# A change to a kernel

A Trainium2 kernel in Tile. Each change is traced through the code before it is run; then its result is given, and at the end why.

## The inputs

From the reference program:

~~~python
D_MODEL = 1024
BATCH = 1
SEQ = 512
DEPTH = 2
N_MIXERS = 4
RMS_EPS = 1e-6
LN_EPS = 1e-5
SSD_EXPAND = 2
SSD_D_INNER = SSD_EXPAND * D_MODEL
SSD_HEAD_DIM = 64
SSD_N_HEADS = SSD_D_INNER // SSD_HEAD_DIM
SSD_N_GROUPS = 8
SSD_HEADS_PER_GROUP = SSD_N_HEADS // SSD_N_GROUPS
SSD_D_STATE = 128
SSD_CONV = 4
SSD_CHUNK = 128
SSD_BC_DIM = SSD_N_GROUPS * SSD_D_STATE
SSD_CONV_DIM = SSD_D_INNER + 2 * SSD_BC_DIM
SSD_IN_DIM = SSD_D_INNER + SSD_CONV_DIM + SSD_N_HEADS
CONF_WIDTH = D_MODEL
CONF_KERNEL = 31
LRU_WIDTH = 1280
LRU_BLOCK = 256
LRU_N_BLOCKS = LRU_WIDTH // LRU_BLOCK
LRU_CONV = 4
LRU_C = 8.0
SGU_CHUNK = 128
SGU_FFN = 4 * D_MODEL
SGU_HALF = SGU_FFN // 2
SGU_GROUPS = 8
SGU_GROUP_DIM = SGU_HALF // SGU_GROUPS
FFN_HIDDEN = 2816
FFN_CONV = 3
_first_inputs = first_inputs
_narrow_inputs = first_inputs
DEPTH_2 = 1
MEM_LEN = 256
MLA_HEADS = 8
QK_NOPE = 64
QK_ROPE = 32
V_HEAD = 64
Q_LORA = 256
KV_LORA = 256
ROPE_THETA = 10000.0
Q_BLOCK = 128
S5_GROUP_CH = 16
def setup_inputs(seed=0):
    out = dict(first_inputs(seed))
    for name, value in second_inputs(seed + 1).items():
        if name != "x":
            out[name + "_2"] = value
    return out
def setup_inputs(seed=0):
    import zlib
    import numpy as np
    out = dict(_drawn_inputs(seed))
    spreads = {}
    factors = {}
    for name, (base, spread) in spreads.items():
        noise = np.random.default_rng([zlib.crc32(name.encode()), seed]).standard_normal(out[name].shape)
        drawn = base * np.exp(spread * noise) if base else spread * noise
        out[name] = __import__('jax').numpy.asarray(drawn.astype(out[name].dtype))
    for name, factor in factors.items():
        out[name] = (out[name] * factor).astype(out[name].dtype)
    return out
~~~

## The kernel

This version passes the check below. Parts that the changes do not touch are left out, as marked.

~~~python
from contextlib import ExitStack
import numpy as np
import concourse.bass as bass
import concourse.tile as tile
from concourse import mybir
from concourse._compat import with_exitstack
from concourse.masks import make_identity
F32 = mybir.dt.float32
F32R = mybir.dt.float32r
BF16 = mybir.dt.bfloat16
I32 = mybir.dt.int32
AF = mybir.ActivationFunctionType
# ... lines 13 to 16 left out
P = 128
S = 512
NT = S // P
D = 1024
KD = D // P
UNIT = 2048
# ... lines 23 to 26 left out
def tile_model(ctx: ExitStack, tc: tile.TileContext, a: dict, out: bass.AP, stop=None, start=None):
    nc = tc.nc
    V, A, G, T = nc.vector, nc.scalar, nc.gpsimd, nc.tensor
    const = ctx.enter_context(tc.tile_pool(name="const", bufs=1))
    misc = ctx.enter_context(tc.tile_pool(name="misc", bufs=2))
    pacc = ctx.enter_context(tc.tile_pool(name="pacc", bufs=4, space=PSUM))
    paux = ctx.enter_context(tc.tile_pool(name="paux", bufs=4, space=PSUM))
    dram = ctx.enter_context(tc.tile_pool(name="dram", bufs=1, space=DRAM))
    dense = ctx.enter_context(ExitStack())
    wp = dense.enter_context(tc.tile_pool(name="wp", bufs=3))
    xpool = dense.enter_context(tc.tile_pool(name="xpool", bufs=1))
    stream = dict(raw=(wp, 2), part=(wp, 2))
    def aux(shape, dt=F32):
        return paux.tile(shape, dt, name="aux", tag="aux")
    def bank():
        return pacc.tile([P, S], F32, name="ps", tag="acc")
    def copy(o, i):
        A.activation(out=o, in_=i, func=AF.Copy)
    ident = const.tile([P, P], F32, name="ident")
    make_identity(nc, ident)
    ones1 = const.tile([P, P], F32, name="ones1")
# ... lines 48 to 53 left out
    rms_eps, ln_eps, inv_d, inv_2048, inv_256 = (cols[:, i:i + 1] for i in range(5))
# ... lines 55 to 78 left out
    def load_vectors():
        with tc.tile_pool(name="vload", bufs=3) as vp:
            at, cuts = 0, [[] for _ in range(n_blk)]
# ... lines 82 to 98 left out
    def vcol(name, j=0):
        c = vec_at[name] + j
        return vtab[:, c:c + 1]
    def wunit(pieces, n):
# ... lines 103 to 106 left out
        hi = pp.tile([P, UNIT], F32R, name="hi", tag="hi", bufs=npt)
        lo = pp.tile([P, UNIT], F32R, name="lo", tag="lo", bufs=npt)
        copy(hi[:, :n], raw[:, :n])
        V.tensor_sub(lo[:, :n], raw[:, :n], hi[:, :n].bitcast(F32))
        return hi, lo
    def wcols(w, k0, kt, *spans):
        n = sum(s for _, s in spans)
        pieces, at = [], 0
        for c0, s in spans:
            src = w[k0:k0 + kt * P, c0:c0 + s].rearrange("(k p) c -> p k c", p=P)
            pieces.append((lambda t, at=at, s=s: t[:, :kt * n].rearrange("p (k c) -> p k c", k=kt)[:, :, at:at + s], src))
            at += s
        return [x[:, :kt * n].rearrange("p (k c) -> p k c", k=kt) for x in wunit(pieces, kt * n)]
    def mm3(ps, ah, al, bh, bl, start, stop):
        T.matmul(ps, lhsT=ah, rhs=bh, start=start, stop=False)
        T.matmul(ps, lhsT=ah, rhs=bl, start=False, stop=False)
        T.matmul(ps, lhsT=al, rhs=bh, start=False, stop=stop)
    def lin_t(w, kt, spans, bh, bl, n=S):
        hi, lo = wcols(w, 0, kt, *spans)
        res = []
        for m in range(0, sum(s for _, s in spans), P):
            ps = bank()
            mt = min(P, hi.shape[2] - m)
            for k in range(kt):
                mm3(ps[:mt, :n], hi[:, k, m:m + mt], lo[:, k, m:m + mt], bh[:, k, :], bl[:, k, :],
                    k == 0, k == kt - 1)
            res.append(ps)
        return res
# ... lines 135 to 145 stand in the diff
        V.reciprocal(r, r)
        return r
    def over_rows(r):
        dg = misc.tile([P, NT, P], F32, name="dg", tag="dg", bufs=1)
        V.tensor_mul(dg, ident[:, None, :].to_broadcast([P, NT, P]), r[:, :, None].to_broadcast([P, NT, P]))
        pb = aux([P, S])
        T.matmul(pb, lhsT=ones1, rhs=dg.rearrange("p a b -> p (a b)"), start=True, stop=True)
        rb = misc.tile([P, S], F32, name="rb", tag="rb", bufs=2)
        copy(rb, pb)
        return rb
    class Squares:
        def __init__(self):
            self.n = 0
            self.acc = misc.tile([P, S], F32, name="acc", tag="acc", bufs=2)
        def add(self, x):
            if self.n == 0:
                A.activation(out=self.acc, in_=x, func=AF.Square)
            else:
                sq = misc.tile([P, S], F32, name="sq", tag="sq", bufs=2)
                A.activation(out=sq, in_=x, func=AF.Square)
                V.tensor_add(self.acc, self.acc, sq)
            self.n += 1
    def scaled_split(xh, xl, x, g):
        A.activation(out=xh, in_=x, func=AF.Copy, scale=g)
        V.scalar_tensor_tensor(xl, in0=x, scalar=g, in1=xh.bitcast(F32), op0=ALU.mult, op1=ALU.subtract)
    xh = xpool.tile([P, KD, S], F32R, name="xh")
    xl = xpool.tile([P, KD, S], F32R, name="xl")
    def first_block(hp):
        h = hp.tile([P, KD, S], F32, name="h")
        class Rms:
            def __init__(self, g):
                self.g, self.sq = g, Squares()
# ... lines 178 to 185 stand in the diff
            nf = 22
            with tc.tile_pool(name="mid", bufs=1) as mp, tc.tile_pool(name="ffn", bufs=2) as fp:
                mh = mp.tile([P, 12, S], F32R, name="mh")
                ml = mp.tile([P, 12, S], F32R, name="ml")
                def conv(ps, j):
                    u = fp.tile([P, S], F32, name="u", tag="u", bufs=3)
                    V.tensor_mul(u, ps, rs)
                    y = fp.tile([P, S], F32, name="y", tag="y", bufs=4)
                    A.activation(out=y, in_=u, func=AF.Identity, bias=vcol(cb, j), scale=vcol(cw, 2 * 44 + j))
                    for d in (1, 2):
                        V.scalar_tensor_tensor(y[:, d:], in0=u[:, :S - d], scalar=vcol(cw, (2 - d) * 44 + j),
                                               in1=y[:, d:], op0=ALU.mult, op1=ALU.add)
                    return y
                for half, (m0, m1) in enumerate(((0, 12), (12, 22))):
                    nk = m1 - m0
                    for m in range(m0, m1, 2):
                        gate = []
                        for q, ps in enumerate(lin_t(up, KD, [(m * P, 2 * P)], xh, xl)):
                            y = conv(ps, m + q)
                            g = fp.tile([P, S], F32, name="g", tag="g", bufs=3)
                            A.activation(out=g, in_=y, func=AF.Silu)
                            gate.append(g)
                        for q, ps in enumerate(lin_t(up, KD, [((nf + m) * P, 2 * P)], xh, xl)):
                            y = conv(ps, nf + m + q)
                            V.tensor_mul(y, y, gate[q])
                            split(mh[:, m + q - m0, :], ml[:, m + q - m0, :], y)
                    for m in range(0, KD, 2):
                        pss = [bank(), bank()]
                        kt = nk // 2
                        for kq in range(2):
                            hi, lo = wcols(down, (m0 + kq * kt) * P, kt, (m * P, 2 * P))
                            for q in range(2):
                                for k in range(kt):
                                    kk = kq * kt + k
                                    mm3(pss[q], hi[:, k, q * P:(q + 1) * P], lo[:, k, q * P:(q + 1) * P],
                                        mh[:, kk, :], ml[:, kk, :], kk == 0, kk == nk - 1)
# ... lines 222 to 225 left out
        def ssd(rs, after):
            w = a["a_in_proj"][0]
            NG, NH = 8, 32
            y_d = dram.tile([16, P, S], F32, name="y_d")
            with ExitStack():
                with tc.tile_pool(name="ssdc", bufs=1) as cp, tc.tile_pool(name="ssd", bufs=2) as sp:
# ... lines 232 to 247 left out
                    with tc.tile_pool(name="ssdt", bufs=1) as tp:
                        hi, lo = wcols(w, 0, KD, (6144, NH))
# ... lines 250 to 252 left out
                        def t32(n):
                            return tp.tile([NH, S], F32, name=n)
# ... lines 255 to 274 left out
                        for c in range(NT):
                            last = acs[:, (c + 1) * P - 1:(c + 1) * P]
                            A.activation(out=de[:, c * P:(c + 1) * P], in_=acs[:, c * P:(c + 1) * P], func=AF.Exp,
                                         scale=-1.0, bias=last)
# ... lines 279 to 285 left out
                    def conv(ps, j, name):
# ... lines 287 to 289 left out
                        A.activation(out=o, in_=u, func=AF.Identity, bias=vcol("a_conv_b", j),
                                     scale=vcol("a_conv_w", 3 * 32 + j))
# ... lines 292 to 299 left out
                    for g in range(NG):
# ... lines 301 to 347 left out
                        for c in range(NT - 1):
                            up = aux([P, 4, 64])
# ... lines 350 to 358 left out
                        for q in range(2):
                            py = aux([P, S])
# ... lines 361 to 374 left out
                with tc.tile_pool(name="ymid", bufs=1) as mp:
# ... lines 376 to 399 left out
        def conformer(rs, after):
            with tc.tile_pool(name="conf", bufs=1) as cp:
                cc = cp.tile([P, KD, S], F32, name="cc")
                conformer_conv(rs, cc)
                conformer_out(cc, after)
        def conformer_conv(rs, cc):
            with tc.tile_pool(name="cft", bufs=2) as fp:
# ... lines 407 to 410 left out
                for m in range(0, KD, 2):
# ... lines 412 to 425 left out
                    for q in range(2):
# ... lines 427 to 439 left out
                        A.activation(out=c, in_=gg[:, j, 30:], func=AF.Identity, bias=vcol("b_dw_b", j),
                                     scale=vcol("b_dw_w", 30 * KD + j))
# ... lines 442 to 445 left out
        def conformer_out(cc, after):
            with tc.tile_pool(name="cout", bufs=1) as cp:
# ... lines 448 to 467 left out
        with tc.tile_pool(name="xload", bufs=4) as lp:
            xs = []
# ... lines 470 to 526 left out
    def layer_norm(x, g, b, sp, n=D):
# ... lines 528 to 534 left out
        A.activation(out=r, in_=mv[:, 1:2], func=AF.Sqrt, bias=ln_eps)
# ... lines 536 to 540 left out
    def turn_split(bh, bl, src, nt, k):
        pt = aux([P, nt, P])
        for t in range(nt):
            T.transpose(pt[:, t, :], src(t)[:, k * P:(k + 1) * P], ident)
        split(bh, bl, pt.rearrange("p a b -> p (a b)"))
    def sin_cos(sp, ang, cosv, sinv, shape, tag):
# ... lines 547 to 549 left out
        c1 = 6.28125
        c2 = float(np.float32(np.float64(int((two_pi - c1) * 2.0 ** 22)) / 2.0 ** 22))
        c3 = float(np.float32(two_pi - c1 - c2))
        V.tensor_scalar(k, ang, 1.0 / two_pi, None, op0=ALU.mult)
        V.tensor_scalar(k, k, magic, None, op0=ALU.add)
        V.tensor_scalar(k, k, magic, None, op0=ALU.subtract)
        for c in (c1, c2, c3):
            V.scalar_tensor_tensor(ang, in0=k, scalar=-c, in1=ang, op0=ALU.mult, op1=ALU.add)
        lim = 3.1415925
        V.tensor_scalar(ang, ang, lim, -lim, op0=ALU.min, op1=ALU.max)
        A.activation(out=sinv, in_=ang, func=AF.Sin)
        V.scalar_tensor_tensor(k, in0=ang, scalar=-1.0, in1=ang, op0=ALU.mult, op1=ALU.max)
        V.tensor_scalar(k, k, -1.0, float(np.pi / 2), op0=ALU.mult, op1=ALU.add)
        A.activation(out=cosv, in_=k, func=AF.Sin)
    def final_norm(h, r, x_d):
        rs = over_rows(r)
        with tc.tile_pool(name="xop", bufs=2) as sp:
            for k in range(KD):
                V.scalar_tensor_tensor(h[:, k, :], in0=h[:, k, :], scalar=vcol("norm_final", k), in1=rs,
                                       op0=ALU.mult, op1=ALU.mult)
            for t in range(NT):
                xo = sp.tile([P, D], F32, name="xo", tag="xo")
                for k4 in range(0, KD, 4):
                    pt = aux([P, 4, P])
                    for k in range(4):
                        T.transpose(pt[:, k, :], h[:, k4 + k, t * P:(t + 1) * P], ident)
# ... lines 576 to 619 stand in the diff
            hi, lo = wcols(w_in, 0, KD, (512, 32))
            ps = bank()
            for k in range(KD):
                mm3(ps[:32], hi[:, k, :], lo[:, k, :], xh[:, k, :], xl[:, k, :], k == 0, k == KD - 1)
            krt = sp.tile([32, S], F32, name="krt", tag="krt", bufs=1)
            V.tensor_mul(krt, ps[:32], rs[:32])
            posi = sp.tile([P, NT], I32, name="posi", tag="posi", bufs=1)
            nc.sync.dma_start(out=posi, in_=a["positions_2"][0].rearrange("(t p) -> p t", p=P))
# ... lines 628 to 634 left out
            V.tensor_mul(ang, pos[:, :, None].to_broadcast([P, NT, 16]), fr[:, None, :].to_broadcast([P, NT, 16]))
# ... lines 636 to 638 left out
            def rope(x, c, s, shape):
                x1, x2 = x[..., 0:16], x[..., 16:32]
                tt = [sp.tile(shape, F32, name=f"rt{i}", tag=f"rt{i}", bufs=1) for i in range(4)]
                for t, u, v in zip(tt, (x1, x2, x2, x1), (c, s, c, s)):
                    V.tensor_mul(t, u, v)
                V.tensor_sub(x1, tt[0], tt[1])
                V.tensor_add(x2, tt[2], tt[3])
            krn = sp.tile([P, NT, 32], F32, name="krn", bufs=1)
            pt = aux([P, NT, 32])
            for t in range(NT):
                T.transpose(pt[:, t, :], krt[:, t * P:(t + 1) * P], ident[:32, :32])
            V.tensor_copy(krn, pt)
            rope(krn, cosn, sinn, [P, NT, 16])
            for nm, c0, gn in (("q", 0, "q_norm_g_2"), ("kv", 256, "kv_norm_g_2")):
                fs = []
                for q, ps in enumerate(lin_t(w_in, KD, [(c0, 256)], xh, xl)):
# ... lines 655 to 663 left out
                if nm == "q":
                    hi, lo = wcols(a["w_uq_2"][0], 0, 2, (0, 768))
                    cuts = ((0, 384), (384, 384))
                else:
                    hi, lo = wcols(a["w_ukv_2"][0], 0, 2, (0, 1024))
                    cuts = ((0, 512), (512, 512))
                for t in range(NT):
# ... lines 671 to 684 left out
                    if nm == "q":
                        rope(xt[:, :, 64:96], *[x[:, t, None, :].to_broadcast([P, 8, 16]) for x in (cosn, sinn)], [P, 8, 16])
                    else:
                        V.tensor_copy(xt[:, :, 64:96], krn[:, t, None, :].to_broadcast([P, 8, 32]))
                    for h4 in (0, 4):
                        pt = aux([P, 4, P])
                        for j in range(4):
                            T.transpose(pt[:96, j, :], xt[:, h4 + j, :], ident)
                        xo = sp.tile([96, 4, P], F32, name="qko", tag="qko", bufs=2)
                        copy(xo, pt[:96])
                        dst = q_d if nm == "q" else k_d
                        nc.sync.dma_start(out=dst[h4:h4 + 4, :, tk].rearrange("h p t -> p h t"), in_=xo)
    def attend(sp, hd, po, q_d, k_d, vn, cmask):
        sc = 96 ** -0.5
        qt = sp.tile([96, S], F32, name="qt", tag="qt")
        kt = sp.tile([96, S], F32, name="kt", tag="kt")
        nc.sync.dma_start(out=qt, in_=q_d[hd])
        nc.sync.dma_start(out=kt, in_=k_d[hd])
        for i in range(NT):
            n = (i + 1) * P
            ps = aux([P, S])
            T.matmul(ps[:, :n], lhsT=qt[:, i * P:n], rhs=kt[:, :n], start=True, stop=True)
            V.tensor_add(ps[:, i * P:n], ps[:, i * P:n], cmask)
            mx = sp.tile([P, 4], F32, name="mx", tag="mx", bufs=4)
            V.reduce_max(mx[:, 0:1], ps[:, :n], axis=AX.X)
            V.tensor_scalar(mx[:, 1:2], mx[:, 0:1], -sc, None, op0=ALU.mult)
            pr = sp.tile([P, S], F32, name="pr", tag="pr")
            A.activation(out=pr[:, :n], in_=ps[:, :n], func=AF.Exp, bias=mx[:, 1:2], scale=sc, accum_out=mx[:, 2:3])
            V.reciprocal(mx[:, 3:4], mx[:, 2:3])
            V.tensor_scalar(pr[:, :n], pr[:, :n], mx[:, 3:4], None, op0=ALU.mult)
            pt = aux([P, S])
            for b in range(i + 1):
                T.transpose(pt[:, b * P:(b + 1) * P], pr[:, b * P:(b + 1) * P], ident)
            pp = sp.tile([P, S], F32, name="pp", tag="pp")
            copy(pp[:, :n], pt[:, :n])
            o0 = (hd % 2) * 64
# ... lines 721 to 741 stand in the diff
                    nc.sync.dma_start(out=t, in_=src)
                return t
            are = r16("are", a["s5_a_re_2"][0].rearrange("(q g) p -> q (g p)", g=2))
            aim = r16("aim", a["s5_a_im_2"][0].rearrange("(q g) p -> q (g p)", g=2))
            ldt = tp.tile([16, 2], F32, name="ldt")
            nc.sync.dma_start(out=ldt, in_=a["s5_log_dt_2"][0].rearrange("(q g) -> q g", g=2))
            A.activation(out=ldt, in_=ldt, func=AF.Exp)
            dtr, mag, th, cth, sth, t0, t1 = (r16(f"r{i}") for i in range(7))
            V.tensor_copy(dtr.rearrange("q (g p) -> q g p", g=2), ldt[:, :, None].to_broadcast([16, 2, 64]))
            V.tensor_mul(mag, are, dtr)
            A.activation(out=mag, in_=mag, func=AF.Exp)
            V.tensor_mul(th, aim, dtr)
            sin_cos(tp, th, cth, sth, [16, P], "s5sc")
            abr, abi, cfr, cfi = (r16(f"c{i}") for i in range(4))
            V.tensor_mul(abr, mag, cth)
            V.tensor_mul(abi, mag, sth)
            V.tensor_scalar(abr, abr, 1.0, None, op0=ALU.subtract)
            V.tensor_mul(t0, are, are)
            V.tensor_mul(t1, aim, aim)
            V.tensor_add(t0, t0, t1)
            V.reciprocal(t0, t0)
            V.tensor_mul(cfr, abr, are)
            V.tensor_mul(t1, abi, aim)
            V.tensor_add(cfr, cfr, t1)
            V.tensor_mul(cfr, cfr, t0)
            V.tensor_mul(cfi, abi, are)
            V.tensor_mul(t1, abr, aim)
            V.tensor_sub(cfi, cfi, t1)
            V.tensor_mul(cfi, cfi, t0)
# ... lines 771 to 777 stand in the diff
            tb = tp.tile([P, 16, 16], F32, name="tb")
            cr, ci = (stt[:, i, :, None].to_broadcast([P, 16, 16]) for i in range(2))
            V.tensor_mul(bb[:, 0], cr, braw[:, 0])
            V.tensor_mul(tb, ci, braw[:, 1])
            V.tensor_sub(bb[:, 0], bb[:, 0], tb)
# ... lines 783 to 886 stand in the diff
            mh = mp.tile([P, KD, S], F32R, name="mgh")
            ml = mp.tile([P, KD, S], F32R, name="mgl")
            for m in range(0, KD, 2):
                ya = lin_t(a["w_mla_o_2"][0], 4, [(m * P, 2 * P)], ath, atl)
                ym = []
                for q in range(2):
                    g1 = mp.tile([P, S], F32, name="g1", tag="g1", bufs=2)
                    nc.sync.dma_start(out=g1, in_=g_d[m + q])
# ... lines 895 to 900 left out
                yv = lin_t(a["w_s5_glu_2"][0], 4, [(m * P, 2 * P)], sh, sl)
                yg = lin_t(a["w_s5_glu_2"][0], 4, [(D + m * P, 2 * P)], sh, sl)
                for q in range(2):
                    g2 = mp.tile([P, S], F32, name="g2", tag="g2", bufs=2)
                    nc.sync.dma_start(out=g2, in_=g_d[8 + m + q])
                    u = mp.tile([P, S], F32, name="sgu", tag="sgu", bufs=2)
                    A.activation(out=u, in_=yg[q], func=AF.Sigmoid)
                    if stop in ("mla", "s5"):
                        V.tensor_mul(u, u, yv[q])
                        if stop == "s5":
                            dump_t(u, m + q)
                        continue
                    V.tensor_mul(u, u, g2)
                    V.tensor_mul(u, u, yv[q])
                    V.tensor_add(u, u, ym[q])
                    split(mh[:, m + q, :], ml[:, m + q, :], u)
            if stop in ("mla", "s5"):
                return
            for t in range(NT):
                nc.sync.dma_start(out=xn[:, t, :], in_=x_d[t])
            lin_n(a["w_out_2"][0], KD, mh, ml, lambda t, n0, ps: V.scalar_tensor_tensor(
                xn[:, t, n0:n0 + S], in0=xn[:, t, n0:n0 + S], scalar=ALPHA, in1=ps, op0=ALU.mult, op1=ALU.add))
    def lin_n(w, kt, bh, bl, done):
        for n0 in range(0, D, S):
            pss = [bank() for _ in range(NT)]
            for k0 in range(0, kt, 4):
                hi, lo = wcols(w, k0 * P, 4, (n0, S))
# ... lines 928 to 935 left out
        pt = aux([P, NT, P])
# ... lines 937 to 944 left out
    def cross_attention(xn):
        M = 2
        with ExitStack() as st:
            cp = st.enter_context(tc.tile_pool(name="xat", bufs=1))
# ... lines 949 to 964 left out
            vn = cp.tile([P, M, S], F32, name="xvn")
# ... lines 966 to 969 left out
            for k0 in (0, 4):
                hi, lo = wcols(wkv, k0 * P, 4, (S, S))
                for t in range(M):
                    for k in range(4):
                        kk = k0 + k
# ... lines 975 to 985 left out
            for hd in range(4):
# ... lines 987 to 1006 left out
                po = aux([P, S])
# ... lines 1008 to 1012 left out
    NE, CAP = 64, 104
    N_OVER = -(-S // CAP) - 1
    def moe(xn):
# ... lines 1016 to 1018 left out
        with ExitStack() as st:
            cp = st.enter_context(tc.tile_pool(name="moec", bufs=1, side="right"))
            stream["raw"] = (st.enter_context(tc.tile_pool(name="moer", bufs=1, side="right")), 4)
            with tc.tile_pool(name="route", bufs=1) as rp:
# ... lines 1023 to 1032 left out
            with tc.tile_pool(name="moew", bufs=2) as sp:
# ... lines 1034 to 1055 left out
                with tc.For_i(0, n, 1) as j:
# ... lines 1057 to 1065 left out
                    w1 = sp.tile([CAP, 1], F32, name="mw1", tag="mw1", bufs=1)
# ... lines 1067 to 1086 left out
        ps = lin_t(a["w_router_2"][0], KD, [(0, NE)], xh, xl)[0]
        lg = rp.tile([NE, S], F32, name="lg")
        copy(lg, ps[:NE])
        pt = aux([P, NT, NE])
# ... lines 1091 to 1093 left out
        A.activation(out=sc, in_=pt, func=AF.Sigmoid)
# ... lines 1095 to 1102 left out
        before = rp.tile([P, 8, 8], F32, name="before")
        G.affine_select(out=before, in_=ones1[:, 0:64].rearrange("p (i j) -> p i j", i=8), pattern=[[1, 8], [-1, 8]],
                        compare_op=ALU.is_gt, fill=0.0, base=0, channel_multiplier=0)
# ... lines 1106 to 1109 left out
        V.tensor_tensor(cmp_, gj, gi, op=ALU.is_gt)
        V.tensor_tensor(eq, gj, gi, op=ALU.is_equal)
# ... lines 1112 to 1114 left out
        V.reduce_sum(rank, cmp_, axis=AX.X)
        V.tensor_scalar(rank, rank, 3.5, None, op0=ALU.is_lt)
        V.tensor_scalar(rank, rank, 1.0, 1e30, op0=ALU.subtract, op1=ALU.mult)
# ... lines 1118 to 1125 left out
        V.tensor_tensor(mask, rest, sel, op=ALU.not_equal)
        V.tensor_mul(wm, sc, mask)
        ws = rp.tile([P, NT], F32, name="rws")
        V.reduce_sum(ws, wm, axis=AX.X)
        V.reciprocal(ws, ws)
        V.tensor_mul(wm, wm, ws[:, :, None].to_broadcast([P, NT, NE]))
        V.tensor_scalar(wm, wm, 2.5, None, op0=ALU.mult)
# ... lines 1133 to 1137 left out
        G.affine_select(out=ub, in_=ob, pattern=[[1, P]], compare_op=ALU.is_gt, fill=0.0, base=0, channel_multiplier=-1)
# ... lines 1139 to 1145 left out
        V.scalar_tensor_tensor(posm, in0=mask, scalar=-far, in1=pp, op0=ALU.mult, op1=ALU.add)
        V.tensor_scalar(posm, posm, far, None, op0=ALU.add)
        rr = cp.tile([P, NT, NE, 5], BF16, name="rr")
        pcol = rp.tile([P, 1], F32, name="pcol")
        G.iota(pcol, pattern=[[0, 1]], base=1, channel_multiplier=1, allow_small_or_imprecise_dtypes=True)
# ... lines 1151 to 1164 left out
        one = rp.tile([P, N_OVER * NE], F32, name="mone")
        V.memset(one, 1.0)
        cs = rp.tile([P, N_OVER * NE], F32, name="mcs")
        V.tensor_tensor_scan(cs, one, f1, 0.0, op0=ALU.mult, op1=ALU.add)
# ... lines 1169 to 1172 left out
        G.iota(ev, pattern=[[0, N_OVER], [1, NE]], base=0, channel_multiplier=0, allow_small_or_imprecise_dtypes=True)
        G.iota(bv, pattern=[[CAP, N_OVER], [0, NE]], base=CAP, channel_multiplier=0, allow_small_or_imprecise_dtypes=True)
        hit = rp.tile([P, N_OVER * NE], F32, name="mhit")
        V.scalar_tensor_tensor(hit, in0=cs, scalar=pcol, in1=f1, op0=ALU.is_equal, op1=ALU.mult)
# ... lines 1177 to 1194 left out
    G.iota(irow, pattern=[[1, P]], base=0, channel_multiplier=0, allow_small_or_imprecise_dtypes=True)
    pad = const.tile([P, 1], F32, name="pad")
    G.iota(pad, pattern=[[0, 1]], base=S + 1, channel_multiplier=1, allow_small_or_imprecise_dtypes=True)
# ... lines 1198 to 1218 left out
    def shared(sp, xn, acc_d):
# ... lines 1220 to 1223 left out
        for ps in lin_t(w, KD, [(0, 256)], xh, xl):
# ... lines 1225 to 1227 left out
        for q, ps in enumerate(lin_t(w, KD, [(256, 256)], xh, xl)):
            V.tensor_mul(gs[q], gs[q], ps)
            split(hh[:, q, :], hl[:, q, :], gs[q])
        hi, lo = wcols(a["w_sh_down_2"][0], 0, 2, (0, D))
# ... lines 1232 to 1244 left out
    class Expert:
        def __init__(self, sp, idx, wgt, wgu, wdn):
            self.sp, self.idx, self.wgt, self.wgu, self.wdn = sp, idx, wgt, wgu, wdn
# ... lines 1248 to 1262 left out
        def up(self):
            ps = bank()[:CAP]
            for k in range(KD):
                hi, lo = self.gu[k // 4]
                mm3(ps, self.gh[:, k, :], self.gl[:, k, :], hi[:, k % 4, :], lo[:, k % 4, :], k == 0, k == KD - 1)
            self.hx = self.sp.tile([CAP, 256], F32, name="hx", tag="hx", bufs=2)
            A.activation(out=self.hx, in_=ps[:, 0:256], func=AF.Silu)
            V.tensor_mul(self.hx, self.hx, ps[:, 256:512])
        def turn_mid(self):
            pt = aux([P, 2, CAP])
            for k in range(2):
                T.transpose(pt[:, k, :], self.hx[:, k * P:(k + 1) * P], ident[:CAP, :CAP])
            self.hh = self.sp.tile([P, 2, CAP], F32R, name="ehh", tag="ehh", bufs=2)
            self.hl = self.sp.tile([P, 2, CAP], F32R, name="ehl", tag="ehl", bufs=2)
            split(self.hh, self.hl, pt)
        def down(self, acc_d):
            hi, lo = self.dn
            y = self.sp.tile([CAP, D], F32, name="ey", tag="ey", bufs=2)
            for n0 in (0, S):
                ps = bank()[:CAP]
                for k in range(2):
                    mm3(ps, self.hh[:, k, :], self.hl[:, k, :], hi[:, k, n0:n0 + S], lo[:, k, n0:n0 + S], k == 0, k == 1)
                A.activation(out=y[:, n0:n0 + S], in_=ps, func=AF.Copy, scale=self.wgt)
            G.indirect_dma_start(out=acc_d, out_offset=IO(ap=self.idx, axis=0), in_=y, in_offset=None, compute_op=ALU.add)
    def moe_inputs(xn):
        for k in range(KD):
            turn_split(xh[:, k, :], xl[:, k, :], lambda t: xn[:, t, :], NT, k)
    if start == "moe":
        xn = dense.enter_context(tc.tile_pool(name="xnp", bufs=1)).tile([P, NT, D], F32, name="xn")
        for t in range(NT):
            nc.sync.dma_start(out=xn[:, t, :], in_=a["x"][0, t * P:(t + 1) * P, :])
        moe_inputs(xn)
        moe(xn)
        return
    x_d = dram.tile([NT, P, D], F32, name="x_d")
    g_d = dram.tile([16, P, S], F32, name="g_d")
    with tc.tile_pool(name="hp", bufs=1, side="right") as hp:
# ... lines 1300 to 1307 stand in the diff
        return
    with tc.tile_pool(name="ln", bufs=1) as lp:
        gb = [bcast_row(lp, a[n][0], D, n) for n in ("ln1_g_2", "ln1_b_2")]
        for t in range(NT):
            layer_norm(xn[:, t, :], *gb, lp)
    if stop == "x1":
        return dump_n(xn)
    for k in range(KD):
        turn_split(xh[:, k, :], xl[:, k, :], lambda t: xn[:, t, :], NT, k)
    cross_attention(xn)
    with tc.tile_pool(name="ln", bufs=1) as lp:
# ... lines 1319 to 1342 left out
~~~

## The check

Each version is built for the chip and then run in the instruction-level simulator with its race detector on. The run must end, and the outputs must be finite and agree with the reference within bounds. A version can fail by a data race, a semaphore race, a deadlock, NaN or inf, wrong values, a read of memory that it has not written, or a refusal by the build. The simulator fills memory that was never written with NaN and refuses most reads of bytes that still belong to an earlier tile. Tile gives a tile its slot at its first write; tiles of one tag take their slots in the order in which the code first writes them, while other ready work may be reordered; a deadlock over slots is found when the kernel is built. The race detector takes semaphore waits and drains, with what follows from them, as order. Queue order serves between TensorE's matmuls and transposes, except in the row-tile case below; on another engine it does not order a compute instruction's write after an earlier compute instruction's read, whatever the distance. It also counts as data races, when nothing orders them, two engines on one PSUM bank and 32-partition quadrant, reads included; two matmuls from different row tiles of one tiling mode into one bank and quadrant; and two Pool instructions in which different Q7 cores both read or both write the same 16 partitions, the cores being counted from each operand's start partition. A wait on an engine's compute instruction covers its earlier compute instructions. Most reads of SBUF or PSUM bytes last written under another tensor's name are refused, padding included.

## Change 1, to the kernel above

~~~diff
--- before.py
+++ after.py
@@ -135,11 +135,11 @@
     def split(xh, xl, x):
         copy(xh, x)
         V.tensor_sub(xl, x, xh.bitcast(F32))
-    def rstd_cols(tiles, inv, eps=None):
+    def rstd_cols(tiles, inv, eps=None, by4=False):
         pn = aux([P, NT])
         for t in range(NT):
             for i, x in enumerate(tiles):
-                T.matmul(pn[:, t:t + 1], lhsT=x[:, t * P:(t + 1) * P], rhs=inv, start=i == 0,
+                T.matmul(pn[:, t:t + 1], lhsT=x[:, t::NT] if by4 else x[:, t * P:(t + 1) * P], rhs=inv, start=i == 0,
                          stop=i == len(tiles) - 1)
         r = misc.tile([P, NT], F32, name="rn", tag="rn", bufs=4)
         A.activation(out=r, in_=pn, func=AF.Sqrt, bias=rms_eps if eps is None else eps)
@@ -178,8 +178,8 @@
             def add(self, k):
                 self.sq.add(h[:, k, :])
                 scaled_split(xh[:, k, :], xl[:, k, :], h[:, k, :], vcol(self.g, k))
-            def finish(self):
-                return rstd_cols([self.sq.acc], inv_d)
+            def finish(self, by4=False):
+                return rstd_cols([self.sq.acc], inv_d, by4=by4)
         def conv_ffn(i, rs, after):
             up, down = a["f_up_w"][i], a["f_down_w"][i]
             cw, cb = f"f_conv_w{i}", f"f_conv_b{i}"
@@ -576,44 +576,55 @@
                     copy(xo[:, k4 * P:(k4 + 4) * P], pt.rearrange("p a b -> p (a b)"))
                 nc.sync.dma_start(out=x_d[t], in_=xo)
         return rs
-    def hybrid(rs, g_d):
+    def hybrid(rs, r4, g_d):
         w_in = a["w_in_2"][0]
         q_d = dram.tile([8, 96, S], F32, name="q_d")
         k_d = dram.tile([8, 96, S], F32, name="k_d")
         with ExitStack() as st:
             s5 = st.enter_context(tc.tile_pool(name="s5", bufs=1))
-            ut = s5.tile([P, 4, S], F32, name="ut")
             vn = s5.tile([P, NT, 8, 64], F32, name="vn")
             cmask = s5.tile([P, P], F32, name="cmask")
             V.memset(cmask, 0.0)
             G.affine_select(out=cmask, in_=cmask, pattern=[[-1, P]], compare_op=ALU.is_ge, fill=-1e30, base=0,
                             channel_multiplier=1)
-            for m in range(0, 4, 2):
-                for q, ps in enumerate(lin_t(w_in, KD, [(544 + m * P, 2 * P)], xh, xl)):
-                    V.tensor_mul(ut[:, m + q, :], ps, rs)
-            s5t = s5_tables(s5)
+            ut = s5.tile([P, 16, P], F32, name="ut")
+            with tc.tile_pool(name="uin", bufs=1) as up:
+                u4 = up.tile([P, NT, S], F32, name="u4")
+                pss = [bank() for _ in range(NT)]
+                for k0 in (0, 4):
+                    hi, lo = wcols(w_in, k0 * P, 4, (544, S))
+                    for t in range(NT):
+                        for k in range(4):
+                            kk = k0 + k
+                            mm3(pss[t], xh[:, kk, t::NT], xl[:, kk, t::NT], hi[:, k, :], lo[:, k, :], kk == 0, kk == KD - 1)
+                for t in range(NT):
+                    A.activation(out=u4[:, t, :], in_=pss[t], func=AF.Copy, scale=r4[:, t:t + 1])
+                for b in range(4):
+                    pt = aux([P, 4, P])
+                    for j in range(4):
+                        q = 4 * b + j
+                        T.transpose(pt[:, j, :], u4[:, :, q * 32:(q + 1) * 32], ident)
+                    copy(ut[:, 4 * b:4 * b + 4, :], pt)
+            sy = S5(s5)
             mla_project(rs, w_in, q_d, k_d, vn)
             with tc.tile_pool(name="gate", bufs=2) as gp, tc.tile_pool(name="attw", bufs=2) as sp:
                 at0 = sp.tile([P, 4, S], F32, name="at0", bufs=1)
+                for b in range(4):
+                    sy.tables(sp, b)
+                    po = bank()
+                    for hd in (2 * b, 2 * b + 1):
+                        attend(sp, hd, po, q_d, k_d, vn, cmask)
+                    copy(at0[:, b, :], po)
+                    sy.block(sp, b, ut)
                 for m in range(0, 16, 2):
                     for q, ps in enumerate(lin_t(w_in, KD, [(1056 + m * P, 2 * P)], xh, xl)):
                         gt = gp.tile([P, S], F32, name="gt", tag="gt")
                         V.tensor_mul(gt, ps, rs)
                         A.activation(out=gt, in_=gt, func=AF.Sigmoid)
                         nc.sync.dma_start(out=g_d[m + q], in_=gt)
-                with tc.high_priority(offset=560):
-                    po = None
-                    for hd in range(8):
-                        if hd % 2 == 0:
-                            po = bank()
-                        attend(sp, hd, po, q_d, k_d, vn, cmask)
-                        if hd % 2 == 1:
-                            copy(at0[:, hd // 2, :], po)
-                        s5_scan(sp, s5t, ut, 2 * hd)
-                        s5_scan(sp, s5t, ut, 2 * hd + 1)
                 for m in range(4):
                     split(xh[:, m, :], xl[:, m, :], at0[:, m, :])
-                    split(xh[:, 4 + m, :], xl[:, 4 + m, :], ut[:, m, :])
+                    split(xh[:, 4 + m, :], xl[:, 4 + m, :], ut[:, 4 * m:4 * m + 4, :].rearrange("p a b -> p (a b)"))
     def mla_project(rs, w_in, q_d, k_d, vn):
         with tc.tile_pool(name="mlap", bufs=2) as sp:
             lat = {}
@@ -721,21 +732,30 @@
             for b in range(i + 1):
                 T.matmul(po[o0:o0 + 64, i * P:n], lhsT=vn[:, b, hd, :], rhs=pp[:, b * P:(b + 1) * P],
                          start=b == 0, stop=b == i)
-    def s5_tables(s5):
-        stt = s5.tile([P, 5, 16], F32, name="stt")
-        bb = s5.tile([P, 2, 16, 16], F32, name="bb")
-        rot = s5.tile([P, 2, 16, P], F32, name="rot")
-        pw = s5.tile([P, 2, 16], F32, name="pw")
-        par = s5.tile([P, 2], F32, name="par")
-        cn = s5.tile([P, 4, 2, 64], F32, name="cn")
-        onesf = ones1
-        zt = [s5.tile([P, 2, P], F32, name=f"zt{i}") for i in range(2)]
-        et = s5.tile([P, 4, 2, P], F32, name="et")
-        cc = s5.tile([P, 2, P], F32, name="cc5")
-        for z in zt:
-            V.memset(z, 0.0)
-        V.memset(et, 0.0)
-        with tc.tile_pool(name="s5t", bufs=1) as tp:
+    class S5:
+        def __init__(self, s5):
+            self.bb = s5.tile([P, 2, 16, 16], F32, name="bb")
+            self.cz = s5.tile([P, 2, 16, 32], F32, name="cz")
+            self.cq = s5.tile([P, 2, 16, 16], F32, name="cq")
+            self.ap = s5.tile([P, 2, 5, 16], F32, name="apow")
+            self.ar = s5.tile([P, 2, 4, 16], F32, name="arev")
+            self.ph = s5.tile([P, 2, 16], F32, name="ph")
+            self.m4 = s5.tile([P, 16], F32, name="m4")
+            self.dc = s5.tile([P, 16], F32, name="dc")
+            self.rot = s5.tile([P, 2, 4, P], F32, name="rot")
+            self.mg = s5.tile([P, 4, P], F32, name="mg")
+            self.wz = s5.tile([P, 2, 4, 4, 2, 16], F32, name="wz")
+            self.wt = s5.tile([P, 2, 4, P], F32, name="wt")
+            self.ca = s5.tile([P, 2, 4, 5, 2, 16], F32, name="ca")
+            self.tt = s5.tile([P, 4, 4, 32], F32, name="tt")
+            self.xs = s5.tile([P, 2, 4, P], F32, name="xs")
+            for x in (self.wz, self.tt, self.xs, self.ca):
+                G.memset(x, 0.0)
+            for t in range(4):
+                nc.sync.dma_start(out=self.dc[32 * t:32 * t + 32, :], in_=a["s5_d_2"][0].rearrange("(q r) -> r q", r=32))
+            with tc.tile_pool(name="s5t", bufs=1) as tp:
+                self.consts(tp)
+        def consts(self, tp):
             def r16(name, src=None):
                 t = tp.tile([16, P], F32, name=name)
                 if src is not None:
@@ -771,7 +791,9 @@
             pt = aux([P, 5, 16])
             for i, x in enumerate((cfr, cfi, mag, cth, sth)):
                 T.transpose(pt[:, i, :], x, ident[:16, :16])
+            stt = tp.tile([P, 5, 16], F32, name="stt")
             V.tensor_copy(stt, pt)
+            bb, ap, ar, ph, m4 = self.bb, self.ap, self.ar, self.ph, self.m4
             braw = tp.tile([P, 2, 16, 16], F32, name="braw")
             for i, nm in enumerate(("s5_b_re_2", "s5_b_im_2")):
                 nc.sync.dma_start(out=braw[:, i], in_=a[nm][0].rearrange("(q g) p h -> (g p) q h", g=2))
@@ -783,104 +805,149 @@
             V.tensor_mul(bb[:, 1], cr, braw[:, 1])
             V.tensor_mul(tb, ci, braw[:, 0])
             V.tensor_add(bb[:, 1], bb[:, 1], tb)
+            pn = tp.tile([P, 2, 16], F32, name="pn")
+            def cmul(o, x, y):
+                V.tensor_mul(o[0], x[0], y[0])
+                V.tensor_mul(pn[:, 0], x[1], y[1])
+                V.tensor_sub(o[0], o[0], pn[:, 0])
+                V.tensor_mul(o[1], x[0], y[1])
+                V.tensor_mul(pn[:, 1], x[1], y[0])
+                V.tensor_add(o[1], o[1], pn[:, 1])
+            def at(d):
+                return ap[:, 0, d, :], ap[:, 1, d, :]
+            V.memset(ap[:, 0, 0, :], 1.0)
+            V.memset(ap[:, 1, 0, :], 0.0)
+            for i in range(2):
+                V.tensor_mul(ap[:, i, 1, :], stt[:, 2, :], stt[:, 3 + i, :])
+            cmul(at(2), at(1), at(1))
+            cmul(at(3), at(2), at(1))
+            cmul(at(4), at(2), at(2))
+            for d in range(4):
+                V.tensor_copy(ar[:, :, 3 - d, :], ap[:, :, d, :])
+            p2 = tp.tile([P, 2, 16], F32, name="p2")
+            c1 = stt[:, 3, :], stt[:, 4, :]
+            cmul((p2[:, 0], p2[:, 1]), c1, c1)
+            cmul((ph[:, 0], ph[:, 1]), (p2[:, 0], p2[:, 1]), (p2[:, 0], p2[:, 1]))
+            V.tensor_mul(m4, stt[:, 2, :], stt[:, 2, :])
+            V.tensor_mul(m4, m4, m4)
             pid = tp.tile([P, 2], I32, name="pid")
+            par = tp.tile([P, 2], F32, name="par")
             G.iota(pid[:, 0:1], pattern=[[0, 1]], base=0, channel_multiplier=1)
             V.tensor_scalar(pid[:, 1:2], pid[:, 0:1], 4, 1, op0=ALU.logical_shift_right, op1=ALU.bitwise_and)
             V.tensor_copy(par[:, 1:2], pid[:, 1:2])
             V.tensor_scalar(par[:, 0:1], par[:, 1:2], -1.0, 1.0, op0=ALU.mult, op1=ALU.add)
+            cn = tp.tile([P, 4, 2, 64], F32, name="cn")
             for i, nm in enumerate(("s5_c_re_2", "s5_c_im_2")):
                 nc.sync.dma_start(out=cn[:, :, i, :], in_=a[nm][0].rearrange("(t g) h p -> (g h) t p", t=4))
             V.tensor_scalar(cn[:, :, 1, :], cn[:, :, 1, :], -1.0, None, op0=ALU.mult)
-            pn = tp.tile([P, 4, 16], F32, name="pn")
-            V.memset(rot[:, 0, :, 0:1], 1.0)
-            V.memset(rot[:, 1, :, 0:1], 0.0)
-            V.tensor_copy(pw, stt[:, 3:5, :])
-            rt_ = tp.tile([P, 2, 16, 64], F32, name="rtmp")
+            cc = tp.tile([P, 4, 2, P], F32, name="cc5")
+            for o in range(2):
+                V.tensor_scalar(cc[:, :, :, o * 64:(o + 1) * 64], cn, par[:, o:o + 1], None, op0=ALU.mult)
+            for i in range(2):
+                pt = aux([P, 4, P])
+                for t in range(4):
+                    T.transpose(pt[:, t, :], cc[:, t, i, :], ident)
+                copy(self.cz[:, i].rearrange("p q c -> p (q c)"), pt.rearrange("p a b -> p (a b)"))
+            V.tensor_add(self.cq, self.cz[..., 0:16], self.cz[..., 16:32])
+        def tables(self, sp, b):
+            qs = slice(4 * b, 4 * b + 4)
+            rot, ph, wz, wt, ca, tt = self.rot, self.ph, self.wz, self.wt, self.ca, self.tt
+            pw = sp.tile([P, 2, 4], F32, name="s5pw", tag="s5pw", bufs=1)
+            pn = sp.tile([P, 3, 4], F32, name="s5pn", tag="s5pn", bufs=1)
+            rt = sp.tile([P, 2, 4, 64], F32, name="s5rt", tag="s5rt", bufs=1)
+            G.memset(rot[:, 0, :, 0:1], 1.0)
+            G.memset(rot[:, 1, :, 0:1], 0.0)
+            G.tensor_copy(pw, ph[:, :, qs])
             n = 1
             while n < P:
-                c, s = (pw[:, i, :, None].to_broadcast([P, 16, n]) for i in range(2))
+                c, s = (pw[:, i, :, None].to_broadcast([P, 4, n]) for i in range(2))
                 r0, r1 = rot[:, 0, :, 0:n], rot[:, 1, :, 0:n]
                 d0, d1 = rot[:, 0, :, n:2 * n], rot[:, 1, :, n:2 * n]
-                u, v = rt_[:, 0, :, 0:n], rt_[:, 1, :, 0:n]
-                V.tensor_mul(u, r0, c)
-                V.tensor_mul(v, r1, s)
-                V.tensor_sub(d0, u, v)
-                V.tensor_mul(u, r0, s)
-                V.tensor_mul(v, r1, c)
-                V.tensor_add(d1, u, v)
-                V.tensor_mul(pn[:, 0, :], pw[:, 0, :], pw[:, 0, :])
-                V.tensor_mul(pn[:, 1, :], pw[:, 1, :], pw[:, 1, :])
-                V.tensor_mul(pn[:, 2, :], pw[:, 0, :], pw[:, 1, :])
-                V.tensor_sub(pw[:, 0, :], pn[:, 0, :], pn[:, 1, :])
-                V.tensor_scalar(pw[:, 1, :], pn[:, 2, :], 2.0, None, op0=ALU.mult)
+                u, v = rt[:, 0, :, 0:n], rt[:, 1, :, 0:n]
+                G.tensor_mul(u, r0, c)
+                G.tensor_mul(v, r1, s)
+                G.tensor_sub(d0, u, v)
+                G.tensor_mul(u, r0, s)
+                G.tensor_mul(v, r1, c)
+                G.tensor_add(d1, u, v)
                 n *= 2
-        return dict(bb=bb, rot=rot, pw=pw, par=par, cn=cn, onesf=onesf, zt=zt, et=et, cc=cc, mag=stt[:, 2, :], py=None)
-    def s5_scan(sp, s5, ut, q):
-        bb, rot, pw, par, cn, zt, et, cc = (s5[n] for n in ("bb", "rot", "pw", "par", "cn", "zt", "et", "cc"))
-        t4, r4 = divmod(q, 4)
-        if r4 == 0:
+                if n < P:
+                    G.tensor_mul(pn[:, 0, :], pw[:, 0, :], pw[:, 0, :])
+                    G.tensor_mul(pn[:, 1, :], pw[:, 1, :], pw[:, 1, :])
+                    G.tensor_mul(pn[:, 2, :], pw[:, 0, :], pw[:, 1, :])
+                    G.tensor_sub(pw[:, 0, :], pn[:, 0, :], pn[:, 1, :])
+                    G.tensor_add(pw[:, 1, :], pn[:, 2, :], pn[:, 2, :])
+            copy(self.mg, self.m4[:, qs, None].to_broadcast([P, 4, P]))
+            G.memset(self.mg[:, :, 0:1], 0.0)
+            def combine(dst, x, y, n, ops):
+                for i in range(2):
+                    t0, t1 = (sp.tile([P, 4, n, 16], F32, name=f"s5m{k}", tag=f"s5m{k}", bufs=1) for k in range(2))
+                    V.tensor_mul(t0, x[0], y[i])
+                    V.tensor_mul(t1, x[1], y[1 - i])
+                    for g in range(2):
+                        h = slice(64 * g, 64 * g + 64)
+                        V.tensor_tensor(dst(i, g)[h], t0[h], t1[h], op=ops[i])
+            def over(x, n):
+                return [x[:, i].rearrange("p d q -> p q d")[:, qs, :, None].to_broadcast([P, 4, n, 16]) for i in range(2)]
+            def each(x, n):
+                return [x[:, i, qs, None, :].to_broadcast([P, 4, n, 16]) for i in range(2)]
+            combine(lambda i, g: wz[:, i, :, :, g, :], over(self.ar, 4), each(self.bb, 4), 4, (ALU.subtract, ALU.add))
+            copy(ca[:, :, :, 0].rearrange("p i q g h -> p i q (g h)"), self.cz[:, :, qs, :])
+            combine(lambda i, g: ca[:, i, :, 1:5, g, :], over(self.ap[:, :, 1:5, :], 4), each(self.cq, 4), 4,
+                    (ALU.add, ALU.subtract))
             for i in range(2):
-                for o in range(2):
-                    V.tensor_scalar(cc[:, i, o * 64:(o + 1) * 64], cn[:, t4, i, :], par[:, o:o + 1], None, op0=ALU.mult)
-            pt = aux([P, 2, P])
-            for i in range(2):
-                T.transpose(pt[:, i, :], cc[:, i, :], ident)
+                pt = aux([P, 4, P])
+                for j in range(4):
+                    T.transpose(pt[:, j, :], wz[:, i, j].rearrange("p s g h -> p (s g h)"), ident)
+                copy(wt[:, i], pt)
+            pk = aux([P, 4, P])
             for j in range(4):
-                V.tensor_copy(et[:, j, :, j * 32:(j + 1) * 32], pt[:, :, j * 32:(j + 1) * 32])
-            s5["py"] = bank()
-        py = s5["py"]
-        z = zt[q % 2]
-        if q > 1:
-            o = ((q - 2) % 4) * 32
-            V.memset(z[:, :, o:o + 32], 0.0)
-        for g2 in range(2):
-            ps_ = slice(g2 * 64, (g2 + 1) * 64)
-            V.tensor_copy(z[ps_, :, r4 * 32 + g2 * 16:r4 * 32 + g2 * 16 + 16], bb[ps_, :, q, :])
-        pt = aux([P, 2, P])
-        for i in range(2):
-            T.transpose(pt[:, i, :], z[:, i, :], ident)
-        btt = sp.tile([P, 2, P], F32, name="btt", tag="btt")
-        copy(btt, pt)
-        pu = [aux([P, S]), aux([P, S])]
-        for i in range(2):
-            T.matmul(pu[i], lhsT=btt[:, i, :], rhs=ut[:, t4, :], start=True, stop=True)
-        p3 = [x.rearrange("p (c t) -> p c t", c=NT) for x in pu]
-        rc, rsn = (rot[:, i, q, None, :].to_broadcast([P, NT, P]) for i in range(2))
-        v0, v1, w0, w1, ta = (sp.tile([P, NT, P], F32, name=x, tag=x, bufs=1) for x in ("s5a", "s5b", "s5c", "s5d", "s5e"))
-        V.tensor_mul(v0, p3[0], rc)
-        V.tensor_mul(ta, p3[1], rsn)
-        V.tensor_add(v0, v0, ta)
-        V.tensor_mul(v1, p3[1], rc)
-        V.tensor_mul(ta, p3[0], rsn)
-        V.tensor_sub(v1, v1, ta)
-        mg = sp.tile([P, P], F32, name="mg", tag="mg")
-        V.tensor_scalar(mg, s5["onesf"], s5["mag"][:, q:q + 1], None, op0=ALU.mult)
-        ini = [0.0, 0.0]
-        for c in range(NT):
-            for w_, v_, i0 in ((w0, v0, ini[0]), (w1, v1, ini[1])):
-                V.tensor_tensor_scan(w_[:, c, :], mg, v_[:, c, :], i0, op0=ALU.mult, op1=ALU.add)
-            if c < NT - 1:
-                i4 = sp.tile([P, 4], F32, name="i4", tag="i4", bufs=4)
-                e0, e1 = w0[:, c, P - 1:P], w1[:, c, P - 1:P]
-                pr_, pi_ = pw[:, 0, q:q + 1], pw[:, 1, q:q + 1]
-                V.tensor_scalar(i4[:, 0:1], e1, pi_, None, op0=ALU.mult)
-                V.scalar_tensor_tensor(i4[:, 2:3], in0=e0, scalar=pr_, in1=i4[:, 0:1], op0=ALU.mult, op1=ALU.subtract)
-                V.tensor_scalar(i4[:, 1:2], e1, pr_, None, op0=ALU.mult)
-                V.scalar_tensor_tensor(i4[:, 3:4], in0=e0, scalar=pi_, in1=i4[:, 1:2], op0=ALU.mult, op1=ALU.add)
-                ini = [i4[:, 2:3], i4[:, 3:4]]
-        V.tensor_mul(v0, w0, rc)
-        V.tensor_mul(ta, w1, rsn)
-        V.tensor_sub(v0, v0, ta)
-        V.tensor_mul(v1, w0, rsn)
-        V.tensor_mul(ta, w1, rc)
-        V.tensor_add(v1, v1, ta)
-        for i, v_ in enumerate((v0, v1)):
-            T.matmul(py, lhsT=et[:, r4, i, :], rhs=v_.rearrange("p c t -> p (c t)"), start=r4 == 0 and i == 0,
-                     stop=r4 == 3 and i == 1)
-        if r4 == 3:
-            u = ut[:, t4, :]
-            V.scalar_tensor_tensor(u, in0=u, scalar=vcol("s5_d_2", t4), in1=py, op0=ALU.mult, op1=ALU.add)
-            A.activation(out=u, in_=u, func=AF.Gelu_apprx_tanh)
+                for i in range(2):
+                    T.matmul(pk[:, j, :], lhsT=wz[:, i, j, 3].rearrange("p g h -> p (g h)")[:, None, :].to_broadcast([P, 4, 32]),
+                             rhs=ca[:, i, j, 0:4].rearrange("p d g h -> p (d g h)"), start=i == 0, stop=i == 1)
+            for s in range(4):
+                ps = slice(32 * s, 32 * s + 32)
+                copy(tt[ps, :, s:, :], pk[ps, :, 0:(4 - s) * 32].rearrange("p q (d c) -> p q d c", c=32))
+            for j in range(4):
+                t = tt[:, j].rearrange("p d c -> p (d c)")
+                V.scalar_tensor_tensor(t, in0=ident, scalar=self.dc[:, 4 * b + j:4 * b + j + 1], in1=t, op0=ALU.mult, op1=ALU.add)
+        def block(self, sp, b, ut):
+            wt, ca, tt, xs = self.wt, self.ca, self.tt, self.xs
+            qs = slice(4 * b, 4 * b + 4)
+            pw = [aux([P, 4, P]) for _ in range(2)]
+            for j in range(4):
+                for i in range(2):
+                    T.matmul(pw[i][:, j, :], lhsT=wt[:, i, j, :], rhs=ut[:, 4 * b + j, :], start=True, stop=True)
+            rc, rsn = self.rot[:, 0], self.rot[:, 1]
+            v0, v1, w0, w1, ta = (sp.tile([P, 4, P], F32, name=x, tag=x, bufs=1) for x in ("s5a", "s5b", "s5c", "s5d", "s5e"))
+            V.tensor_mul(v0, pw[0], rc)
+            V.tensor_mul(ta, pw[1], rsn)
+            V.tensor_add(v0, v0, ta)
+            V.tensor_mul(v1, pw[1], rc)
+            V.tensor_mul(ta, pw[0], rsn)
+            V.tensor_sub(v1, v1, ta)
+            for w, v in ((w0, v0), (w1, v1)):
+                V.tensor_tensor_scan(w.rearrange("p a b -> p (a b)"), self.mg.rearrange("p a b -> p (a b)"),
+                                     v.rearrange("p a b -> p (a b)"), 0.0, op0=ALU.mult, op1=ALU.add)
+            V.tensor_mul(v0, w0, rc)
+            V.tensor_mul(ta, w1, rsn)
+            V.tensor_sub(xs[:, 0, :, 1:], v0[:, :, 0:P - 1], ta[:, :, 0:P - 1])
+            V.tensor_mul(v1, w0, rsn)
+            V.tensor_mul(ta, w1, rc)
+            V.tensor_add(xs[:, 1, :, 1:], v1[:, :, 0:P - 1], ta[:, :, 0:P - 1])
+            py = aux([P, 4, P])
+            for j in range(4):
+                T.matmul(py[:, j, :], lhsT=ut[:, 4 * b + j, :], rhs=tt[:, j].rearrange("p d c -> p (d c)"), start=True, stop=False)
+                for i in range(2):
+                    T.matmul(py[:, j, :], lhsT=xs[:, i, j, :], rhs=ca[:, i, j, 1:5].rearrange("p d g h -> p (d g h)"),
+                             start=False, stop=i == 1)
+            yb = sp.tile([P, 4, 4, 32], F32, name="s5y", tag="s5y", bufs=1)
+            V.tensor_copy(yb, py.rearrange("p q (t c) -> p t q c", t=4))
+            pt = aux([P, 4, P])
+            for t in range(4):
+                T.transpose(pt[:, t, :], yb[:, t].rearrange("p q c -> p (q c)"), ident)
+            A.activation(out=ut[:, qs, :].rearrange("p a b -> p (a b)").rearrange("p (c t) -> p t c", t=4), in_=pt,
+                         func=AF.Gelu_apprx_tanh)
     def merge(xn, x_d, g_d):
         ath, atl, sh, sl = xh[:, 0:4, :], xl[:, 0:4, :], xh[:, 4:8, :], xl[:, 4:8, :]
         with tc.tile_pool(name="mrg", bufs=1) as mp:
@@ -1300,8 +1367,8 @@
         fb = first_block(hp)
         if fb is None:
             return
-        rs = final_norm(fb[0], fb[1].finish(), x_d)
-    hybrid(rs, g_d)
+        rs, r4 = final_norm(fb[0], fb[1].finish(), x_d), fb[1].finish(True)
+    hybrid(rs, r4, g_d)
     xn = dense.enter_context(tc.tile_pool(name="xnp", bufs=1)).tile([P, NT, D], F32, name="xn")
     merge(xn, x_d, g_d)
     if stop in ("mla", "s5"):
~~~

### Trace

1. Hunks in order.
 - `rstd_cols` and `finish` gain `by4`, with `lhsT=x[:, t::NT]`. One more aux bank and one more "rn" tile.
 - `hybrid`: `ut` becomes [P,16,P]; pool "uin" with `u4`; four banks of tag "acc"; `S5(s5)`; a loop over `b` calling `tables`, `attend`, `block`. The `high_priority` block goes.
 - `S5.__init__` and `consts`: new persistent tiles `cz`, `cq`, `ap`, `ar`, `ph`, `m4`, `dc`, `wz`, `wt`, `ca`, `tt`, `xs`, `mg`, and a smaller `rot`.
 - `tables` and `block`: Pool phase table, DVE products, transposes, matmuls, two scans, `ut` overwritten with the result.
 - The tail passes `r4`.

2. `r4`. With `by4`, `x[:, t::NT]` takes tokens t, t+4, …, 128 of them, so `pn[c,t]` is the mean square of token 4c+t. `finish(True)` runs after `final_norm`, which rewrites `h`. It reads `self.sq.acc`, a misc tile that `final_norm` does not write. "rn" has four buffers and `r4` is read early in `hybrid`. Values are right.

3. Projection. `mm3(pss[t], xh[:, kk, t::NT], ..., hi[:, k, :], ...)` gives [c, 512 channels]. Starts at kk=0, stops at kk=7. `wcols(w_in, k0*P, 4, (544, S))` fills 4·512 = 2048 = UNIT. Four banks at once equal the pacc count, and each is released by `A.activation(... scale=r4[:, t:t + 1])` without a further acc tile. No slot cycle.

4. Turning. `u4[:, :, q*32:(q+1)*32]` is [P,4,32], free order (t, ch). Transposed, `pt[:, j, :]` is [(t ch), c], so `ut[t*32+ch, q, c]` holds token 4c+t. For b=0, j=0: q=0; for b=3, j=3: q=15, channels 480..511. Is a three-dimensional `in_` legal? Operands are a start plus step/count pairs with partitions from dim 0, which this keeps. The front end's shape check is not visible, so a small build risk remains.

5. Powers. `cmul` writes `o` never aliasing `x` or `y`: at(2) from at(1), at(3) from 2 and 1, at(4) from 2 and 2. `ar[:, :, 3-d]` takes a^d, so index s holds a^(3-s). `ph` is (cos, sin) raised to the fourth through `p2`; `m4` is mag squared twice. Both belong to a^4, one step of four tokens.

6. C tables. `cc[:, t, i, o*64:...] = cn*par_o`; its transpose puts even groups in rows 0-63 and odd groups in 64-127. Columns t*128+(g h) flatten to q=4t+pair, 32 each, matching `cz`. Off-parity entries are zero, so `cq`, the sum of the two 16-column halves, holds each half's own C. The imaginary part carries the factor -1.0.

7. `combine` for `wz`: i=0 is x0·y0 − x1·y1, i=1 is x0·y1 + x1·y0. For `ca` with y1=−Cim: i=0 needs Cre·are − Cim·aim = y0·x0 + y1·x1, the `add`; i=1 needs −(Cre·aim + Cim·are) = x0·y1 − x1·y0, the `subtract`. The signs hold. Free patterns are (q,n,16), three dims, which fits the three 3-D patterns the Trainium skill's DVE operand page gives for tensor_tensor. Both inputs start at partition 64g, one quadrant, so the held-instruction hang of the VectorE page does not arise.

8. Unwritten bytes? `combine` fills only the diagonal halves of `wz` and of `ca` d=1..4. The rest was zeroed by `for x in (self.wz, self.tt, self.xs, self.ca): G.memset(x, 0.0)` and no later write dirties it. `ca` d=0 takes all 32 columns of `cz`, zeros included. `mg` is fully copied, then column 0 cleared. `dc` is written by four DMAs over all 128 rows.

9. Is `G.memset(x, 0.0)` over a tile with five free dims encodable? `wz` and `ca` are contiguous, so they describe one run, but whether the builder merges dims is not printed. This is a possible H, not shown.

10. `pk`: the lhsT broadcast [P,4,32] repeats B over four row blocks. Columns are (lag, ch). `tt[ps, :, s:, :]` for s=0 takes 128 columns, for s=3 only 32 at d=3: K at lag d−s. Rows below the diagonal stay zero. `scalar_tensor_tensor(t, in0=ident, scalar=dc...)` adds D at (s=d, ch=c). `tt` lags are rewritten each b before that add, so D does not accumulate.

11. Pool chain, n=1: `r0` is column 0, `d0` column 1. n=64 fills columns 64..127, `rt` is 64 wide, and `pw` is squared only `if n < P`. All operands start at partition 0, so each Q7 core keeps its own 16 partitions, and no PSUM operand is used on Pool.

12. `block`: `pw[i][:, j, :]` = Σ a^(3-s)·B·u[4c+s]. Derotation is p0·rc + p1·rsn and p1·rc − p0·rsn. The flat scan over 512 columns restarts at 0, 128, 256, 384 because `self.mg[:, :, 0:1]` is zero. `xs[:, i, :, 1:]` takes X at columns 0..126, column 0 stays zero: the carry X(c−1). With `ca[..., 1:5]` the output d gets C·a^(d+1)·X(c−1). Indices agree.

13. Banks. In `py` the group for j runs start, middle, stop before j+1 starts. The PSUM page says `first_mm` clears bits over the whole bank, not data, so finished groups keep their sums. `pk` is sequential too. Each DVE instruction reads at most one PSUM tensor.

14. Output. `yb` is [c,t,q,ch]; its transposes give [(q ch), c] per t. The write into `ut[:, qs, :]` viewed "(c t) -> p t c" puts token 4c+t at column 4c+t. `ut[:, qs]` is overwritten only after the `py` matmuls that read it, a dependency Tile tracks. The closing `split` flattens 4·128 = 512 tokens.

15. Slots. Aux order per b: two turn tiles, `pk`, attention's pairs, `pw` ×2, `py`, `pt`. None waits on a tile more than three later. `po` is held only until `copy(at0[:, b, :], po)`.

16. Space. s5 grows from about 44 to 51 KiB; attw's S5 part from about 13 to 16 KiB. Streaming 48, xh/xl 32, misc about 14, s5 51, attw about 40, gate 4 come near 189 KiB plus constants against about 208. The "mlap" total cannot be formed, as lines are left out; `wcols` units there are unchanged. Late allocation in `s5` after "uin" closes matches `cp.tile` for `rr` made while `rp` is open.

17. `a["s5_d_2"][0].rearrange("(q r) -> r q", r=32)` needs a 1-D row of 512; the array's shape is not printed, so this stays open.

18. Weighing: the arithmetic, layouts, zero fills and bank order all agree. The riskiest access is the strided carry plus `tt` sum, closed by `start=False` on the `xs` matmuls and by the initial memsets. The residual risk is a build refusal of an operand's form or of space. The forecast is a pass.

Verdict before the run: it passes the check (chance of passing: 72 in 100).

### Result

The version was refused by the build.

~~~text
AssertionError: matmul: the stationary operand (lhsT) lowers to [[2048, 128], [512, 4], [1, 32]], which must be a [K, M] pattern with exactly one free dimension (got 3 dims including the partition dim); slice or rearrange lhsT so its free dims merge (the compiler back end: "RHS AP can only have one free dimension")
  line 1407, in kernel: tile_model(tc, aps, out)
  line 1371, in tile_model: hybrid(rs, r4, g_d)
  line 606, in hybrid: T.transpose(pt[:, j, :], u4[:, :, q * 32:(q + 1) * 32], ident)
~~~

## Trying a fix

The message refuses a stationary operand with two free dimensions. `u4` is `[P, NT, S]`, so its row is 4·512 = 2048 elements, and `u4[:, :, q * 32:(q + 1) * 32]` keeps 4 tokens at step 512 and 32 channels at step 1. They cannot merge into 128. Change 1's transpose line set this off; step 4 named the risk but dismissed it. A repair can store each q's 128 values in one run, which the evacuation into `u4` can do with the same space. The later `pk` matmul has the same slip: its broadcast lhsT has steps 0 and 1 over 4 and 32. It can take B repeated in a real tile; the tags `s5a` and `s5b`, idle there, hold that without new space.

~~~diff
--- before.py
+++ after.py
@@ -590,5 +590,5 @@
             ut = s5.tile([P, 16, P], F32, name="ut")
             with tc.tile_pool(name="uin", bufs=1) as up:
-                u4 = up.tile([P, NT, S], F32, name="u4")
+                u4 = up.tile([P, 16, NT, 32], F32, name="u4")
                 pss = [bank() for _ in range(NT)]
                 for k0 in (0, 4):
@@ -599,10 +599,11 @@
                             mm3(pss[t], xh[:, kk, t::NT], xl[:, kk, t::NT], hi[:, k, :], lo[:, k, :], kk == 0, kk == KD - 1)
                 for t in range(NT):
-                    A.activation(out=u4[:, t, :], in_=pss[t], func=AF.Copy, scale=r4[:, t:t + 1])
+                    A.activation(out=u4[:, :, t, :], in_=pss[t].rearrange("p (q c) -> p q c", c=32), func=AF.Copy,
+                                 scale=r4[:, t:t + 1])
                 for b in range(4):
                     pt = aux([P, 4, P])
                     for j in range(4):
                         q = 4 * b + j
-                        T.transpose(pt[:, j, :], u4[:, :, q * 32:(q + 1) * 32], ident)
+                        T.transpose(pt[:, j, :], u4[:, q].rearrange("p t c -> p (t c)"), ident)
                     copy(ut[:, 4 * b:4 * b + 4, :], pt)
             sy = S5(s5)
@@ -901,8 +902,12 @@
                     T.transpose(pt[:, j, :], wz[:, i, j].rearrange("p s g h -> p (s g h)"), ident)
                 copy(wt[:, i], pt)
+            wr = [sp.tile([P, 4, P], F32, name=x, tag=x, bufs=1) for x in ("s5a", "s5b")]
+            for i in range(2):
+                copy(wr[i].rearrange("p q (s c) -> p q s c", s=4),
+                     wz[:, i, :, 3].rearrange("p q g h -> p q (g h)")[:, :, None, :].to_broadcast([P, 4, 4, 32]))
             pk = aux([P, 4, P])
             for j in range(4):
                 for i in range(2):
-                    T.matmul(pk[:, j, :], lhsT=wz[:, i, j, 3].rearrange("p g h -> p (g h)")[:, None, :].to_broadcast([P, 4, 32]),
+                    T.matmul(pk[:, j, :], lhsT=wr[i][:, j, :],
                              rhs=ca[:, i, j, 0:4].rearrange("p d g h -> p (d g h)"), start=i == 0, stop=i == 1)
             for s in range(4):
~~~

Both stationary operands become one run of 128 elements, with the old order (t, channel) in `ut` and the old repetition of B in `pk`. `wr` is written fully and last read before `block` first writes `v0` and `v1` of the same tags, so no slot cycle arises. The new copies have three free dimensions. What stays open lies behind the first refusal: the memsets of deep tiles, the shape of `s5_d_2`, and the space total. Chance of passing: 64 in 100.

The patched version passed the check.

The run confirms that the new `u4` layout and `wr` together satisfy the build and give right values in the simulator; it was not run on a chip. Neither hunk was tested alone, so refusal of the old `pk` operand is not proven. The patch cures the fault for the check. Because `wr` shares the tags `s5a` and `s5b`, from the second `b` on its copies wait for the previous block's last uses of `v0` and `v1`.

## Why change 1 failed

The deciding rule, that lhsT has exactly one free dimension, comes from the message. The Trainium skill's TensorE page describes a PE transpose as a matmul, `out = in.T @ identity`, so the rule covers a transpose's input as well. Before the change the transposes of `s5_scan` took `cc[:, i, :]` and `z[:, i, :]`, one adjacent run per partition, and the scan's matmuls took `btt[:, i, :]` and `et[:, r4, i, :]`.

On a chip. The build refuses this version, so no program exists and nothing reaches a chip.

The trace in hindsight. Step 4 asked the right question, "Is a three-dimensional `in_` legal?", and then wrote that "a small build risk remains". It argued from start plus step/count pairs with partitions taken from dim 0. That layout is general to engine operands; the message sets a narrower limit for lhsT, so the general layout did not answer the question. Apart from the `pk` matmul's, the stationary operands printed elsewhere, such as `pr[:, b * P:(b + 1) * P]` and `xs[:, i, j, :]`, each have one free dim.

Step 10 noted that "the lhsT broadcast [P,4,32] repeats B over four row blocks" and checked its values, never its form, although the same question applied there.

Step 9's doubt about `G.memset` on five free dims did not stop the patched version, which keeps that line. Step 18 gave operand form only a residual share of the risk.

To carry over. When a change feeds a sliced or broadcast view to a matmul's lhsT or a transpose's input, write out its steps and counts and confirm that the free dims merge into one.
